# A change to a kernel

A Trainium2 kernel in raw Bass. Each change is traced through the code before it is run; then its result is given, and at the end why.

## The inputs

From the reference program:

~~~python
D_MODEL = 1024
BATCH = 1
SEQ = 1024
DEPTH = 2
DEC_BATCH = 8
DEC_SEQ = 4
PAST_LEN = 256
PAGE_SIZE = 128
N_A_LAYERS = DEPTH // 2
N_B_LAYERS = DEPTH - N_A_LAYERS
D_RNN = D_MODEL
N_RG_BLOCKS = 8
RG_BLOCK = D_RNN // N_RG_BLOCKS
RG_CONV_W = 4
RG_C = 8.0
HEAD_DIM = 64
N_HEADS = D_MODEL // (2 * HEAD_DIM)
D_K = N_HEADS * 2 * HEAD_DIM
D_V = N_HEADS * 2 * HEAD_DIM
ATTN_SCALE = HEAD_DIM ** -0.5
D_FF = 3 * D_MODEL
FFN_CONV_W = 3
N_BUCKETS = 32
MAX_DISTANCE = 128
Q_BLOCK = 128
EPS = 1e-6
NEG_INF = -1e30
kernel_name = 'yoco_rglru_diffattn_step'
~~~

The reference program's inputs, by name, type and shape:

~~~text
x_prompt: float32 [1, 1024, 1024]
x_sample: float32 [8, 4, 1024]
state_rglru_h: float32 [1, 8, 1024]
state_rglru_conv: float32 [1, 8, 3, 1024]
state_ffn_conv: float32 [2, 8, 2, 6144]
cache_k: float32 [20, 128, 8, 2, 64]
cache_v: float32 [20, 128, 8, 128]
page_table: int32 [8, 2]
rel_bias: float32 [32, 8]
norm_mix: float32 [2, 1024]
norm_ffn: float32 [2, 1024]
final_norm: float32 [1024]
rg_w_in: float32 [1, 1024, 2048]
rg_conv_w: float32 [1, 4, 1024]
rg_conv_b: float32 [1, 1024]
rg_w_a: float32 [1, 8, 128, 128]
rg_b_a: float32 [1, 1024]
rg_w_x: float32 [1, 8, 128, 128]
rg_b_x: float32 [1, 1024]
rg_lambda: float32 [1, 1024]
rg_w_out: float32 [1, 1024, 1024]
kv_norm: float32 [1024]
w_kv: float32 [1024, 2048]
attn_w_q: float32 [1, 1024, 1024]
lam_q1: float32 [1, 64]
lam_k1: float32 [1, 64]
lam_q2: float32 [1, 64]
lam_k2: float32 [1, 64]
attn_subln: float32 [1, 128]
attn_w_o: float32 [1, 1024, 1024]
ffn_w_up: float32 [2, 1024, 6144]
ffn_conv_w: float32 [2, 3, 6144]
ffn_conv_b: float32 [2, 6144]
ffn_w_down: float32 [2, 3072, 1024]
~~~

## The kernel

This version passes the check below. Parts that the changes do not touch are left out, as marked.

~~~python
from contextlib import ExitStack
import numpy as np
import concourse.bass as bass
from concourse import mybir
P = 128
D = 1024
KT = D // P
SEQ = 1024
NB, NS = 8, 4
TS = NB * NS
T = SEQ + TS
NCH = 3
# ... lines 13 to 17 left out
NH = 8
HD = 64
DFF = 3072
FT = DFF // P
GROUPS = FT // 2
# ... lines 23 to 31 left out
F_UNITS = 6 * GROUPS
# ... lines 33 to 41 left out
F_ACCS = 12 * GROUPS
# ... lines 43 to 49 left out
def down_acc(a, g, o):
    return a + 4 + g * 12 + (4 if g < GROUPS - 1 else 0) + o
def accs_after():
# ... lines 53 to 57 left out
    def ffn(a):
        r = [up_acc(a, 0, j) + 1 for j in range(4)]
        for g in range(GROUPS):
            if g + 1 < GROUPS:
# ... lines 62 to 69 left out
assert len(AFTER) == NU
# ... lines 71 to 84 left out
def program(nc, I, O, S):
# ... lines 86 to 88 left out
    with ExitStack() as ctx:
        top = [(nc.sbuf_base + 63) // 64 * 64]
        def at(name, shape, dt, offset):
            assert offset + 4 * int(np.prod(shape[1:])) <= nc.sbuf_usable_end, name
# ... lines 93 to 151 left out
        def region(lo, hi):
            o = [lo]
            def place(name, shape, dt=F32):
                t = at(name, shape, dt, o[0])
                o[0] += (4 * int(np.prod(shape[1:])) + 31) // 32 * 32
                assert o[0] <= hi, name
# ... lines 158 to 192 left out
        PS = ctx.enter_context(nc.psum_tensor("psum", [P, 8, 512], F32))
# ... lines 194 to 222 left out
        split_done = sem("split_done")
        s_done, ttr_done, nm_ready, e_done, wc_done, wt_done, wt_read, pv_done, o_read = (
            sem(n) for n in ("s_done", "ttr_done", "nm_ready", "e_done", "wc_done", "wt_done",
                             "wt_read", "pv_done", "o_read"))
        osq_done, var_done, std_done, on_done, ot_done, ot_read = (
            sem(n) for n in ("osq_done", "var_done", "std_done", "on_done", "ot_done", "ot_read"))
        pages_in, pg_in, sb_in = sem("pages_in"), sem("pg_in"), sem("sb_in")
        qp_done, ss_done, snm_done, sexp_done, spn_done, st_done, sc1_done, sw_done, so_done, so_read = (
            sem(n) for n in ("qp_done", "ss_done", "snm_done", "sexp_done", "spn_done", "st_done",
                             "sc1_done", "sw_done", "so_done", "so_read"))
        sosq_done, sored_done, sostd_done, son_done, ot_full = (
            sem(n) for n in ("sosq_done", "sored_done", "sostd_done", "son_done", "ot_full"))
        rg_out = sem("rg_out")
        y_out = sem("y_out")
        dve_step, act_step = sem("dve_step"), sem("act_step")
        TILES = (0, 1, 2, 3, 4, 5, 6, 7)
        SAMPLE_STEP = (1, 9)
        SQUARE_STEP = {11: 0, 3: -1}
# ... lines 241 to 254 stand in the diff
        def one(e):
            return slice(e, e + 1) if isinstance(e, int) else bass.ds(e, 1)
        def some(e, n):
            return slice(e, e + n) if isinstance(e, int) else bass.ds(e, n)
        block = ctx.enter_context(nc.Block())
        def col(c, n=None):
            return COL[:, c:c + 1] if n is None else COL[:, bass.ds(n + c, 1)]
        def as_acc(line):
            return line.rearrange("p (c t) -> p c t", c=NCH)
        def acc(a):
            s = a % 2
            return PS[:, 3 * s:3 * s + 3, 0:CH]
        def tile(region, k, i=None, m=1):
            if i is None:
                return region[:, k, :]
            return region[:, bass.ds(i * m + k, 1), :].rearrange("p a t -> p (a t)")
        def samples(line, hist):
            return line[:, hist + SEQ:hist + SEQ + NB * (hist + NS)].rearrange(
                "p (b s) -> p b s", b=NB)
        def val(base, i=None, m=0):
            return base if i is None else i * m + base
        def wait_acc(eng, a, i=None, m=0):
            eng.wait_ge(acc_done, val(a + 1, i, m))
        def wait_read(eng, a, i=None, m=0):
            eng.wait_ge(acc_free[a % 2], val(a // 2 + 1, i, m // 2))
        def wait_room(eng, a, i=None, m=0):
            if a >= 2:
# ... lines 282 to 306 stand in the diff
            sp.dma_start(COL[:, :], I["columns"]).then_inc(c_in, 16)
            load_weights(0, 0)
            load_weights(1, 1)
            pairs(2, U_O)
            def head(s, h):
                for dst, src in ((QRAW, QT), (KRAW, KTR)):
                    sp.dma_start(dst[s][:, :], src[:, bass.ds(h, 1), 0:SEQ].rearrange(
                        "p a t -> p (a t)")).then_inc(head_in[s], 16)
            def strip(s, h):
                line = S["line"][bass.ds(h, 1), P - 1:P - 1 + P * (LINE - 1)]
                sp.dma_start(BIAS[:, s], line.rearrange("h (p m) -> p (h m)", m=LINE - 1)[:, 0:SEQ]
                             ).then_inc(bias_in[s], 16)
            def pages(j, i=None):
                for g in range(NPG):
                    c = j * NPG + g
                    at_ = slice(c, c + 1) if i is None else bass.ds(i * (2 * NPG) + c, 1)
                    page = sp.value_load(PT[0:1, at_], min_val=0, max_val=NPOOL - 1)
                    sp.dma_start(KC[:, g], I["cache_k"][bass.ds(page, 1)].rearrange(
                        "n d h s -> d (n h) s")).then_inc(pg_in, 16)
                    sp.dma_start(VC[:, g], I["cache_v"][bass.ds(page, 1)].rearrange(
                        "n s h e -> s (n h) e")).then_inc(pg_in, 16)
            for s in range(2):
                sp.wait_ge(vt_out[s], 16 * (KT // 2))
            sp.wait_ge(vts_done, KT)
            wait_read(sp, A_Q)
            head(0, 0)
            wait_read(sp, A_Q + KT - 2)
            wait_read(sp, A_Q + KT - 1)
            sp.wait_ge(line_out, 16)
            strip(0, 0)
            sp.dma_start(PT[:, :], I["page_table"]).then_inc(pages_in, 16)
            head(1, 1)
            strip(1, 1)
            for r in range(2 * NS):
                off = REL0 - PAST - r % NS
                sp.dma_start(SBI[r * NH:(r + 1) * NH, :], S["line"][:, off:off + NKEY]
# ... lines 343 to 349 stand in the diff
                    sp.wait_ge(ttr_done, i * 32 + (2 + (s + 1) * 16))
                    head(s, i * 2 + (2 + s))
                    strip(s, i * 2 + (2 + s))
            sp.wait_ge(so_done, NB - 1)
            pages(NB - 1)
            sp.wait_ge(so_read, NB)
            pairs(U_O, NU)
            for k in range(KT):
                sp.wait_ge(yt_done, k + 1)
                sp.dma_start(O["y"][:, k, :], Y[:, k, :]).then_inc(y_out, 16)
            sp.wait_ge(y_out, 16 * KT)
            sp.wait_ge(rg_out, 32)
            sp.wait_ge(k_out, 16)
            for s in range(2):
                sp.wait_ge(vt_out[s], 16 * (KT // 2))
                sp.wait_ge(FS[s]["tail_out"], 16)
        @block.gpsimd
        def _(pool):
# ... lines 368 to 372 left out
                               base=0, pattern=[[-1, P]], channel_multiplier=1).then_inc(pool_const, 1)
            def split(u, used, i=None, m=0, stride=0):
                s = u % 2
                if used:
                    pool.wait_ge(acc_done, val(used, i, stride))
                pool.wait_ge(w_in[s], val(16 * (u // 2 + 1), i, 8 * m))
                pool.tensor_tensor(CARRY[:, 0:1], EPSC[:, :], EPSC[:, :], ALU.add)
                pool.tensor_scalar(WHI[:, s], WRAW[:, s], 1.0, 0.0, ALU.mult, ALU.add
                                   ).then_inc(w_hi, 1)
                pool.wait_ge(w_hi, val(u + 1, i, m))
                pool.tensor_tensor(WLO[:, s], WRAW[:, s], WHI[:, s].bitcast(F32), ALU.subtract
                                   ).then_inc(w_lo, 1)
            def straight(lo, hi):
                for u in range(lo, hi):
                    split(u, AFTER[u - 2] if u >= 2 else 0)
            def turns(u0, m, n):
                stride = AFTER[u0 + m] - AFTER[u0]
# ... lines 390 to 396 stand in the diff
                n = (GROUPS - 2) // 2
                straight(u0, u0 + 6)
                turns(u0 + 6, 12, n - 1)
                straight(u0 + 6 + 12 * (n - 1), u0 + F_UNITS)
            straight(0, 6)
            turns(6, 6, KT // 2 - 1)
            straight(U_OUT, U_OUT + 2)
            turns(U_OUT + 2, 2, KT // 2 - 1)
# ... lines 405 to 411 stand in the diff
                    for raw, high in ((QRAW, QHI), (KRAW, KHI)):
                        pool.tensor_scalar(high[s][:, :], raw[s][:, :], 1.0, 0.0, ALU.mult, ALU.add
                                           ).then_inc(split_done, 1)
                    pool.wait_ge(split_done, hp * 8 + (4 * s + 2))
                    for raw, high, low in ((QRAW, QHI, QLO), (KRAW, KHI, KLO)):
                        pool.tensor_tensor(low[s][:, :], raw[s][:, :], high[s][:, :].bitcast(F32),
                                           ALU.subtract).then_inc(split_done, 1)
            straight(U_O, U_O + 2)
            turns(U_O + 2, 2, KT // 2 - 1)
            ffn(U_F1)
        @block.tensor
        def _(pe):
            def product(s, k, a, hi, lo, start, stop):
                for w, r, first, final in ((WHI, hi, True, False), (WLO, hi, False, False),
                                           (WHI, lo, False, True)):
                    for c in range(NCH):
                        last = pe.matmul(PS[:, 3 * (a % 2) + c, 0:CH], w[:, s, k, :],
                                         r[:, c * CH:(c + 1) * CH],
                                         start=start and first, stop=stop and final)
                return last
            def unit(u, a, i=None, m=0, stride=0, lows=None, release=False):
                pe.wait_ge(w_lo, val(u + 1, i, m))
# ... lines 434 to 436 left out
                        pe.wait_ge(nlo_done, lows + k + 1)
                    last = product(u % 2, k, a, XNH[:, k, :], XNL[:, k, :], k == 0, k == KT - 1)
                    if release and k < KT - 1:
                        last.then_inc(xn_free, 1)
                last.then_inc(acc_done, 1)
            def norm_sum(r, a):
                pe.wait_ge(sum_done, KT * (r + 1))
                if a is not None:
                    wait_room(pe, a)
                pe.matmul(PS[:, 3, 0:TS], ONES[:, :], Z[2][:, SEQ:T], start=True, stop=True
                          ).then_inc(sum_mm, 1)
                pe.matmul(PS[:, 6, :], ONES[:, :], Z[2][:, 0:512], start=True, stop=True)
                pe.matmul(PS[:, 7, :], ONES[:, :], Z[2][:, 512:SEQ], start=True, stop=True
                          ).then_inc(sum_mm, 1)
                pe.wait_ge(root_done, 2 * r + 1)
            def plain(u0, a0, lows, norm=None, release=False):
                unit(u0, a0, lows=lows)
# ... lines 454 to 460 stand in the diff
                unit(u0 + KT - 1, a0 + KT - 1, release=release)
            def bias_line():
                pe.wait_ge(tab_in, 32)
                pe.wait_ge(dve_const, 1)
                lw = LINE // NCH
                for c in range(NCH):
                    last = pe.matmul(PS[0:NH, 3 + c, 0:lw], TAB[:, :], HOT[:, c * lw:(c + 1) * lw],
                                     start=True, stop=True)
                last.then_inc(line_mm, 1)
                pe.wait_ge(line_read, 1)
            def rg(j, i=None, lows=None):
                u, a = U_RG + 3 * j, A_RG + 4 * j
                unit(u, a, i, 6, 8, lows)
                if lows is not None:
                    norm_sum(0, None)
                    bias_line()
                unit(u + 1, a + 1, i, 6, 8)
                pe.wait_ge(w_lo, val(u + 3, i, 6))
                pe.wait_ge(xcl_ready, val(j + 1, i, 2))
                for g in range(2):
                    wait_room(pe, a + 2 + g, i, 8)
                    product((u + 2) % 2, g, a + 2 + g, XCH[:, :], XCL[:, :], True, True
                            ).then_inc(acc_done, 1)
# ... lines 484 to 490 stand in the diff
                pe.wait_ge(w_lo, U_OUT + j + 1)
                wait_room(pe, A_OUT + j)
                for k in range(KT - 1):
                    if j == 0:
                        pe.wait_ge(nlo_done, KT + k + 1)
                    product(j, k, A_OUT + j, XNH[:, k, :], XNL[:, k, :], k == 0, False)
            pe.wait_ge(nlo_done, 2 * KT)
# ... lines 498 to 504 stand in the diff
            unit(U_OUT + KT - 1, A_OUT + KT - 1, release=True)
            def ffn(l, u0, a0, lows, norm):
                def up(u, a, i=None, lows=None):
                    for j in range(4):
                        unit(u + j, a + j, i, 12, 24, lows if j == 0 else None)
                        if lows is not None and j == 0:
                            norm_sum(norm, a + 1)
                def down(u, a, g, i=None):
                    pe.wait_ge(FS[l]["hl_ready"], val(2 * g + 2, i, 4))
                    for o in range(KT):
                        s = (u + o // 4) % 2
                        if o % 4 == 0:
                            pe.wait_ge(w_lo, val(u + o // 4 + 1, i, 12))
                        wait_room(pe, a + o, i, 24)
                        for t in range(2):
                            h = 2 * (g % 2) + t
                            last = product(s, 2 * (o % 4) + t, a + o, HHI[:, h, :], HLO[:, h, :],
# ... lines 522 to 528 stand in the diff
                g = GROUPS - 1
                u = u0 + 4 + 6 * (g - 1)
                up(u, up_acc(a0, g, 0))
                down(u + 4, down_acc(a0, g - 1, 0), g - 1)
                down(u + 6, down_acc(a0, g, 0), g)
            ffn(0, U_F0, A_F0, 2 * KT, 1)
            plain(U_K, A_K, 3 * KT, norm=2)
            def v_back(j, i=None):
                wait_read(pe, A_V + j, i, 2)
                for b in range(KT):
                    if b % 4 == 0:
                        pe.wait_ge(vtr_read, val(2 * j + b // 4 + 1, i, 4))
                    last = pe.transpose(PS[:, 6 + b // 4, (b % 4) * P:(b % 4 + 1) * P],
                                        Z[j % 2][:, b * P:(b + 1) * P], IDENT[:, :])
# ... lines 543 to 549 stand in the diff
            unit(U_V + KT - 1, A_V + KT - 1, release=True)
            v_back(KT - 2)
            unit(U_Q, A_Q, lows=4 * KT)
            v_back(KT - 1)
            pe.wait_ge(vts_done, KT)
            pe.wait_ge(vtr_read, 2 * KT + 2)
            for h in range(NH):
                last = pe.transpose(PS[0:TS, 6 + h // 4, (h % 4) * P:(h % 4 + 1) * P],
# ... lines 558 to 564 stand in the diff
            wait_read(pe, A_Q + KT - 1)
            pe.wait_ge(vtr_read, 2 * KT + 3)
            def sample_scores(j, hp):
                pe.wait_ge(pg_in, hp * 128 + 64 * (j + 1))
                pe.wait_ge(qp_done, hp * 2 + (j + 1))
                if j or not isinstance(hp, int):
                    pe.wait_ge(ot_read, hp * 4 + (1 if j else -1))
                for h in range(NH):
                    pe.matmul(PS[0:SROWS, 7, 0:PAST], QP[:, h * SROWS:(h + 1) * SROWS],
                              KC[:, :, h, :], start=(h == 0), stop=(h == NH - 1))
                for h in range(NH):
                    last = pe.matmul(PS[0:SROWS, 7, PAST:PAST + TS],
                                     QP[:, h * SROWS:(h + 1) * SROWS], KTR[:, h, SEQ:T],
                                     start=(h == 0), stop=(h == NH - 1))
                last.then_inc(ss_done, 1)
            def sample_transposes(j, hp):
                pe.wait_ge(spn_done, hp * 2 + (j + 1))
                for g in range(NPG):
                    pe.transpose(PS[:, 7, g * P:(g + 1) * P], SPR[:, g * P:(g + 1) * P],
                                 IDENT[:, :])
                pe.transpose(PS[0:TS, 7, NPG * P:(NPG + 1) * P], SPR[:, PAST:PAST + TS],
                             IDENT[:, :]).then_inc(st_done, 1)
            def sample_outputs(j, hp, blocks):
                pe.wait_ge(sw_done, hp * 2 + (j + 1))
                for g in blocks:
                    for h in range(NH):
                        v = VC[:, g, h, :] if g < NPG else VS[:, h, :]
# ... lines 592 to 597 left out
            def turn(hp, first=False, tail=False):
                for t in range(9 if tail else 16):
# ... lines 600 to 616 left out
                    if live(v, first, tail):
# ... lines 618 to 624 left out
                    if live(v, first, tail):
# ... lines 626 to 644 left out
                    if t in OUT_STEP and live(OUT_STEP[t][0], first, tail):
# ... lines 646 to 654 left out
            turns_of(pe, turn)
# ... lines 656 to 664 left out
        def _(act):
# ... lines 666 to 704 left out
                lw = LINE // NCH
                act.activation(BLN[:, :].rearrange("h (c n) -> h c n", c=NCH), PS[0:NH, 3:6, 0:lw],
                               ACT.Copy).then_inc(line_read, 1)
                act.wait_ge(line_read, 1)
                act.dma_start(S["line"].rearrange("h (p i) -> h p i", p=P),
                              BLN[:, :].unsqueeze(1).to_broadcast([NH, P, LINE])
                              ).then_inc(line_out, 16)
            act.wait_ge(c_in, 16)
            for k in range(KT):
                act.wait_ge(x_in[k], 16)
                high(C_GMIX0, k)
                square(0, k)
            act.wait_ge(c_in, 16)
            step(act.activation(SPT[:, 0], COL[:, C_LAM:C_LAM + KT], ACT.Abs))
            act.activation(SPT[:, 1], SPT[:, 0], ACT.Exp, scale=-1.0).then_inc(act_const, 1)
            act.wait_ge(dve_const, 4)
            act.activation(NLAM[:, 0:2], NLAM[:, 0:2], ACT.Exp).then_inc(act_const, 1)
            root(0)
# ... lines 723 to 729 stand in the diff
                               ).then_inc(rec_state, 1)
                act.wait_ge(xc_ready, n + 1)
                act.activation(XCH[:, :], Z[0][:, 0:T], ACT.Copy).then_inc(xch_ready, 1)
                wait_read(act, A_RG + 1, n, 4)
                act.activation(Z[5][:, 0:T], Z[5][:, 0:T], ACT.Gelu_apprx_tanh
                               ).then_inc(gel_ready, 1)
                wait_acc(act, A_RG + 2, n, 4)
                act.activation(as_acc(Z[6][:, 0:T]), acc(A_RG + 2), ACT.Tanh, scale=0.5,
                               bias=HBA[:, bass.ds(n, 1)]).then_inc(acc_free[(A_RG + 2) % 2], 1)
                act.wait_ge(y_done, n + 1)
                wait_read(act, A_RG + 2, n, 4)
                act.activation(Z[2][:, 0:T], Z[6][:, 0:T], ACT.Tanh, scale=SP2[:, bass.ds(n, 1)],
                               bias=SP2[:, bass.ds(n, 1)]).then_inc(s_ready, 1)
                wait_acc(act, A_RG + 3, n, 4)
                act.activation(as_acc(Z[1][:, 0:T]), acc(A_RG + 3), ACT.Tanh, scale=0.5,
                               bias=HBX[:, bass.ds(n, 1)]).then_inc(acc_free[(A_RG + 3) % 2], 1)
                act.activation(Z[3][:, 0:T], Z[6][:, 0:T], ACT.Exp, scale=SPM[:, bass.ds(n, 1)],
                               bias=SPM[:, bass.ds(n, 1)])
# ... lines 748 to 755 left out
            def ffn(l, a0):
                q = FS[l]
                def up(g, i=None):
                    for t in range(2):
                        f = 2 * g + t
                        for v in range(2):
                            n = 2 * f + v
                            if n >= 2:
                                act.wait_ge(q["u_used"], val(n - 1, i, 8))
                            src = (FST[:, v * FT + f] if i is None else
                                   FST[:, bass.ds(i * 4 + (v * FT + f), 1)].rearrange(
                                       "p a b s -> p (a b) s"))
                            act.activation(samples(Z[4 + v], FW - 1)[:, :, 0:FW - 1], src, ACT.Copy
                                           ).then_inc(q["u_state"], 1)
                        act.wait_ge(q["gc_ready"], val(f + 1, i, 4))
                        act.activation(Z[1][:, 0:T], Z[1][:, 0:T], ACT.Gelu_apprx_tanh
                                       ).then_inc(q["gg_ready"], 1)
                        act.wait_ge(q["hf_ready"], val(f + 1, i, 4))
                        if g >= 2:
                            wait_acc(act, down_acc(a0, g - 2, KT - 1), i, 24)
                        act.activation(HHI[:, f % 4, :], Z[2][:, 0:T], ACT.Copy
# ... lines 777 to 783 stand in the diff
                act.wait_ge(q["u_used"], 4 * GROUPS)
                act.dma_start(O["ffn_conv"][l], FTAIL[:, :, :, :]).then_inc(q["tail_out"], 16)
            norm_after_units(1, A_OUT, C_GFFN0, 0)
            act.wait_ge(fst_in, 16)
            ffn(0, A_F0)
            for k in range(KT):
                wait_read(act, down_acc(A_F0, GROUPS - 1, k))
                high(C_GKV, k)
            for k in range(KT):
                square(2, k)
            root(2)
            act.dma_start(S["x"], X[:, :, :]).then_inc(x_out, 16)
            wait_read(act, A_K + KT - 2)
            wait_read(act, A_K + KT - 1)
            act.dma_start(O["k"], KTR[:, :, :]).then_inc(k_out, 16)
            def v_out(j, i=None):
                wait_read(act, A_V + j, i, 2)
                act.activation(VTS[:, j, :] if i is None else
                               VTS[:, bass.ds(i * 2 + j, 1), :].rearrange("p a t -> p (a t)"),
                               Z[j % 2][:, SEQ:T], ACT.Copy).then_inc(vts_done, 1)
                dst = (O["v"][:, j, :] if i is None else
# ... lines 805 to 811 stand in the diff
            for k in range(KT):
                if k < KT - 1:
                    act.wait_ge(xn_free, KT - 1 + k + 1)
                else:
                    wait_acc(act, A_V + KT - 1)
                high(C_GMIX1, k)
            v_out(KT - 1)
            act.wait_ge(k_out, 16)
            def turn(hp, first=False, tail=False):
                for t in range(9 if tail else 16):
                    if not tail:
                        s, i = t // 8, TILES[t % 8]
                        for c in range(2):
                            act.wait_ge(nm_ready, hp * 32 + (2 * t + c + 1))
                            pr = PR[c][:, t % (4 - 2 * c), 0:(i + 1) * P]
                            act.activation(pr, pr, ACT.Exp, bias=MX[:, t % 4, 2 + c:3 + c],
                                           accum_out=SSUM[:, s, c, i:i + 1]).then_inc(e_done, 1)
                    v = t - 2
                    if live(v, first, tail):
                        n = TILES[v % 8] + 1
                        act.wait_ge(wt_done, hp * 16 + (v + 1))
                        if v >= 2 or not first:
# ... lines 834 to 854 left out
                    if t in SQUARE_STEP and live(SQUARE_STEP[t], first, tail):
# ... lines 856 to 859 left out
                    if t in VAR_STEP and live(VAR_STEP[t], first, tail):
# ... lines 861 to 863 left out
                    if t in OUT_STEP and live(OUT_STEP[t][0], first, tail):
# ... lines 865 to 869 left out
            turns_of(act, turn)
# ... lines 871 to 886 left out
            for k in range(KT):
                wait_read(act, down_acc(A_F1, GROUPS - 1, k))
# ... lines 889 to 891 left out
        def _(dve):
# ... lines 893 to 965 left out
            dve.wait_ge(act_const, 1)
            E, TT, W2, PP = SPT[:, 1], SPT[:, 2], SPT[:, 3], SPT[:, 0]
            step(dve.tensor_scalar(TT, E, 2.0, None, ADD))
            step(dve.reciprocal(TT, TT))
            step(dve.tensor_tensor(TT, TT, E, MUL))
            step(dve.tensor_tensor(W2, TT, TT, MUL))
            step(dve.tensor_scalar(PP, W2, 1.0 / 17, None, MUL))
            for d in (15, 13, 11, 9, 7, 5, 3):
                step(dve.scalar_tensor_tensor(PP, PP, 1.0 / d, W2, ADD, MUL))
            step(dve.scalar_tensor_tensor(PP, PP, 1.0, TT, ADD, MUL))
            step(dve.tensor_scalar(W2, COL[:, C_LAM:C_LAM + KT], -2.0, 0.0, MUL, ALU.max))
            step(dve.scalar_tensor_tensor(SP2[:, :], PP, 4.0, W2, MUL, ADD))
            dve.tensor_scalar(SPM[:, :], SP2[:, :], -2.0, None, MUL).then_inc(scal_done, 1)
            dve.wait_ge(act_const, 2)
            step(dve.tensor_tensor(NLAM[:, 2:3], NLAM[:, 1:2], NLAM[:, 0:1], SUB))
            step(dve.tensor_scalar(NLAM[:, 3:4], NLAM[:, 2:3], LAM_INIT, None, SUB))
            step(dve.tensor_copy(CROW[NS * NH:SROWS, :], NLAM[NS * NH:SROWS, 3:4]))
# ... lines 983 to 990 stand in the diff
                dve.wait_ge(rec_state, n + 1)
                wait_read(dve, A_RG, n, 4)
                taps = [col(C_RGW + j * KT, n) for j in range(RW)]
                conv_first(REC, S_, taps, col(C_RGB, n), RW - 1)
                conv_last(REC, S_, XC, taps, RW - 1, xc_ready)
                dve.tensor_copy(RTAIL[:, bass.ds(n, 1), 0, :].rearrange("p a s -> p (a s)"),
                                REC[:, SEQ:SEQ + RW - 1])
                dve.tensor_copy(RTAIL[:, bass.ds(n, 1), 1:NB + 1, :].rearrange("p a b s -> p (a b) s"),
                                samples(REC, RW - 1)[:, :, NS:NS + RW - 1]).then_inc(rec_used, 1)
                dve.wait_ge(xch_ready, n + 1)
                dve.wait_ge(xc_ready, n + 1)
                dve.tensor_tensor(XCL[:, :], XC[:, 0:T], XCH[:, :].bitcast(F32), SUB
                                  ).then_inc(xcl_ready, 1)
                evac(A_RG + 1, G_[:, 0:T], n, 4)
                wait_read(dve, A_RG + 3, n, 4)
                step(dve.scalar_tensor_tensor(TI[:, 0:T], TI[:, 0:T], 1.0, XC[:, 0:T], ADD, MUL))
                dve.wait_ge(sqrt_ready, n + 1)
                step(dve.scalar_tensor_tensor(SQ[:, 0:T], A_[:, 0:T], 1.0, SQ[:, 0:T], ADD, MUL))
                step(dve.scalar_tensor_tensor(SQ[:, 0:T], SQ[:, 0:T], 0.5, TI[:, 0:T], MUL, MUL))
                dve.tensor_scalar(SQ[:, 0:1], TI[:, 0:1], 0.5, None, MUL)
                first = A_[:, SEQ:T:NS]
                step(dve.tensor_tensor(T8[:, :], first,
                                       H0[:, bass.ds(n, 1), :].rearrange("p a b -> p (a b)"), MUL))
                step(dve.tensor_tensor(SQ[:, SEQ:T:NS], SQ[:, SEQ:T:NS], T8[:, :], ADD))
                dve.memset(A_[:, 0:1], 0.0)
                step(dve.memset(first, 0.0))
                step(dve.tensor_tensor_scan(S_[:, 0:T], A_[:, 0:T], SQ[:, 0:T], 0.0, MUL, ADD))
                dve.tensor_copy(HTAIL[:, bass.ds(n, 1), 0:1].rearrange("p a b -> p (a b)"),
                                S_[:, SEQ - 1:SEQ])
                dve.tensor_copy(HTAIL[:, bass.ds(n, 1), 1:NB + 1].rearrange("p a b -> p (a b)"),
# ... lines 1021 to 1027 stand in the diff
                    add_to_x(a0 + k, k)
                    add_square(r, k)
                for k in range(KT - 1):
                    low(m, gain, k)
                add_to_x(a0 + KT - 1, KT - 1)
                low(m, gain, KT - 1)
                add_square(r, KT - 1)
                inverse(r)
            norm_after_units(1, A_OUT, 2, C_GFFN0)
            def ffn(l, a0):
                q = FS[l]
                def taps(g, t, v, i):
                    c = C_FW + l * NFC + v * FT + 2 * g + t
                    return [col(c + j * 2 * FT, None if i is None else i * 4) for j in range(FW + 1)]
                def arrived(g, t, v, i):
                    n = 2 * (2 * g + t) + v
                    if n >= 2:
                        dve.wait_ge(q["u_used"], val(n - 1, i, 8))
                    a = up_acc(a0, g, 2 * t + v)
                    evac_line(a, Z[4 + v], FW - 1, i, 24)
                    dve.wait_ge(q["u_state"], val(n + 1, i, 8))
                    wait_read(dve, a, i, 24)
                    f = 2 * g + t
                    if v:
                        dve.wait_ge(q["vc_ready"], val(f + 1, i, 4))
                    elif f:
                        dve.wait_ge(q["hf_ready"], val(f, i, 4))
# ... lines 1055 to 1069 left out
                def gated(f, i):
                    dve.wait_ge(q["vc_ready"], val(f + 1, i, 4))
                    if f:
                        dve.wait_ge(q["hl_ready"], val(f, i, 4))
                    dve.wait_ge(q["gg_ready"], val(f + 1, i, 4))
                    dve.tensor_tensor(Z[2][:, 0:T], Z[0][:, 0:T], Z[1][:, 0:T], MUL
                                      ).then_inc(q["hf_ready"], 1)
                def low_h(f, i):
                    dve.wait_ge(q["hh_ready"], val(f + 1, i, 4))
                    dve.wait_ge(q["hf_ready"], val(f + 1, i, 4))
                    dve.tensor_tensor(HLO[:, f % 4, :], Z[2][:, 0:T], HHI[:, f % 4, :].bitcast(F32),
                                      SUB).then_inc(q["hl_ready"], 1)
                def group(g, i=None):
                    f = 2 * g
                    def outs(lo, hi):
                        if g:
                            for o in range(lo, hi):
                                add_to_x(down_acc(a0, g - 1, o), o, i, 24)
                    convolved(g, 0, 0, i)
                    convolved(g, 0, 1, i)
                    gated(f, i)
                    low_h(f, i)
                    convolved(g, 1, 0, i)
                    arrived(g, 1, 1, i)
                    w = taps(g, 1, 1, i)
                    conv_first(Z[5], Z[6], w, w[FW], FW - 1)
                    outs(0, 1)
                    conv_last(Z[5], Z[6], Z[1], w, FW - 1, q["gc_ready"])
                    tails(g, 1, 1, i)
                    outs(1, 3)
                    gated(f + 1, i)
                    outs(3, 4)
                    low_h(f + 1, i)
                    outs(4, KT)
# ... lines 1104 to 1114 stand in the diff
                add_to_x(down_acc(A_F0, GROUPS - 1, k), k)
                if k:
                    low(3, C_GKV, k - 1)
            low(3, C_GKV, KT - 1)
# ... lines 1119 to 1125 stand in the diff
            def v_line(j, i=None):
                if j >= 2:
                    dve.wait_ge(vtr_done, val(2 * j - 2, i, 4))
                    dve.wait_ge(vts_done, val(j - 1, i, 2))
                    dve.wait_ge(vt_out[j % 2], val(16 * (j // 2), i, 16))
                evac(A_V + j, Z[j % 2][:, 0:T], i, 2)
            def v_rows(j, i=None):
                at_ = slice(j, j + 1) if i is None else bass.ds(i * 2 + j, 1)
                for b in range(2):
                    dve.wait_ge(vtr_done, val(2 * j + b + 1, i, 4))
                    dve.tensor_copy(V[:, at_, 4 * b:4 * b + 4, :].rearrange("p a t e -> p (a t) e"),
                                    PS[:, 6 + b, :].rearrange("p (t e) -> p t e", t=4)
# ... lines 1138 to 1144 stand in the diff
            v_rows(KT - 4)
            v_line(KT - 2)
            v_rows(KT - 3)
            for k in range(KT - 1):
                low(4, C_GMIX1, k)
            v_line(KT - 1)
            low(4, C_GMIX1, KT - 1)
            v_rows(KT - 2)
            v_rows(KT - 1)
            dve.wait_ge(vtr_done, 2 * KT + 1)
            dve.tensor_copy(VS[:, :, :].rearrange("p (b h) e -> p b h e", b=2),
# ... lines 1156 to 1162 stand in the diff
                                             as_acc(RINV[:, :]), MUL, MUL
                                             ).then_inc(acc_free[(A_Q + s) % 2], 1)
            wait_acc(dve, A_Q + KT - 1)
            step(dve.memset(SMK[:, :], NEG))
            step(dve.memset(QP[:, :], 0.0))
            step(dve.memset(SPR[:, :], 0.0))
            dve.wait_ge(sb_in, 16 * 2 * NS)
            step(dve.tensor_copy(SMK[:, :].rearrange("p (q x) -> p q x", q=NB)[:, :, 0:NS],
                                 SBI[:, PAST:NKEY].unsqueeze(1).to_broadcast([SROWS, NB, NS])))
            def sample_queries(j, hp):
                for c in range(2):
                    q = slice(c * HD, (c + 1) * HD)
                    last = dve.tensor_copy(
                        QP[q, :].rearrange("p (h x) -> p h x", x=SROWS + 1)[
                            :, :, c * NS * NH:(c + 1) * NS * NH:NH],
                        QT[q, :, some(hp * (2 * NS) + (SEQ + NS * j), NS)])
                last.then_inc(qp_done, 1)
            def sample_maxima(j, hp):
# ... lines 1181 to 1202 left out
            def turn(hp, first=False, tail=False):
                for t in range(9 if tail else 16):
# ... lines 1205 to 1208 left out
                    if live(v, first, tail):
                        h = v // 8
                        dve.wait_ge(pv_done, hp * 16 + (v + 1))
                        if v % 8 == 0 and not first:
# ... lines 1213 to 1215 left out
                    if not tail:
# ... lines 1217 to 1220 left out
                        if t >= 2 or not first:
# ... lines 1222 to 1235 left out
                    if live(v, first, tail):
# ... lines 1237 to 1239 left out
                        if v > 0 or not first:
# ... lines 1241 to 1252 left out
                                sample_maxima(j, hp)
                            if t == SAMPLE_STEP[j] + 1:
                                sample_weights(j, hp)
                            if t == SAMPLE_STEP[j] + 3:
                                sample_combine(j, hp)
                    if t in VAR_STEP and live(VAR_STEP[t], first, tail):
                        h = VAR_STEP[t]
                        dve.wait_ge(osq_done, hp * 2 + (h + 1))
                        step(dve.tensor_reduce(SM[:, 0], OQS[:, :, :], X_AXIS, ADD))
                        s0 = SSUM[:, h % 2, 0, :]
                        step(dve.tensor_tensor(SM[:, 1], s0, s0, MUL))
                        dve.scalar_tensor_tensor(SM[:, 1], SM[:, 1], P * EPS, SM[:, 0], MUL, ADD
                                                 ).then_inc(var_done, 1)
                    if t in SCALE_STEP and live(SCALE_STEP[t], first, tail):
                        h = SCALE_STEP[t]
                        dve.wait_ge(std_done, hp * 2 + (h + 1))
                        step(dve.reciprocal(SM[:, 2], SM[:, 2]))
# ... lines 1270 to 1277 stand in the diff
            dve.wait_ge(ot_full, 1)
            lows(5, OT)
            dve.wait_ge(x_back, 16)
            norm_after_units(3, A_O, 6, C_GFFN1)
            ffn(1, A_F1)
            for k in range(KT):
                add_to_x(down_acc(A_F1, GROUPS - 1, k), k)
                add_square(4, k)
            inverse(4)
            for k in range(KT):
                dve.scalar_tensor_tensor(Y[:, k, :], X[:, k, :], col(C_GOUT + k), RINV[:, :],
                                         MUL, MUL).then_inc(yt_done, 1)
_OUTPUTS = {
    "y": (P, KT, T), "rg_h": (P, KT, NB + 1), "rg_conv": (P, KT, NB + 1, RW - 1),
    "ffn_conv": (2, P, 2 * FT, NB + 1, FW - 1), "k": (P, KT, T), "v": (P, KT, T),
}
def _tiles(a, rest=()):
# ... lines 1295 to 1299 left out
def _ffn_units(up, down):
    u = _weight_units(up)
    d = down.reshape(GROUPS, 2, P, 2, 4, P).transpose(0, 3, 2, 4, 1, 5).reshape(GROUPS, 2, P, KT, P)
    ups = [np.stack([u[f], u[FT + f]]) for f in range(FT)]
    parts = [ups[0], ups[1]]
    for g in range(GROUPS):
        if g + 1 < GROUPS:
# ... lines 1307 to 1363 left out
    I = {k: nc.dram_tensor(f"in_{k}", v.shape, dt.from_np(v.dtype), kind="ExternalInput").ap()
         for k, v in inputs.items()}
    O = {k: nc.dram_tensor(f"out_{k}", s, dt.float32, kind="ExternalOutput").ap()
         for k, s in _OUTPUTS.items()}
    S = {k: nc.dram_tensor(f"scratch_{k}", s, dt.float32, kind="Internal").ap()
         for k, s in {"x": (P, KT, T), "line": (NH, P * LINE)}.items()}
# ... lines 1370 to 1384 left out
~~~

## The check

Each version is built for the chip and then run in the instruction-level simulator with its race detector on. The run must end, and the outputs must be finite and agree with the reference within bounds. A version can fail by a data race, a semaphore race, a deadlock, NaN or inf, wrong values, a read of memory that it has not written, or a refusal by the build. The simulator fills memory that was never written with NaN and refuses most reads of bytes that still belong to an earlier tile.

## Change 1, to the kernel above

~~~diff
--- before.py
+++ after.py
@@ -241,14 +241,10 @@
         VAR_STEP = {12: 0, 4: -1}
         SCALE_STEP = {13: 0, 5: -1}
         OUT_STEP = {15: (0, 0), 0: (-2, 1), 7: (-1, 0), 8: (-1, 1)}
-        def turns_of(eng, turn, enter=None, leave=None):
+        def turns_of(eng, turn):
             turn(0, first=True)
-            with eng.Fori(1, NH // 2) as hp:
-                if enter:
-                    enter(hp)
+            for hp in range(1, NH // 2):
                 turn(hp)
-                if leave:
-                    leave()
             turn(NH // 2, tail=True)
         def live(v, first, tail):
             return not tail if v >= 0 else not first
@@ -282,25 +278,18 @@
                 wait_read(eng, a - 2, i, m)
         class Steps:
             def __init__(self, eng, s):
-                self.eng, self.s, self.n, self.i, self.per = eng, s, 0, None, 0
+                self.eng, self.s, self.n = eng, s, 0
             def __call__(self, ins):
                 ins.then_inc(self.s, 1)
                 self.n += 1
-                self.eng.wait_ge(self.s, val(self.n, self.i, self.per))
-            def enter(self, i, per, first=0):
-                self.n -= per * first
-                self.start, self.i, self.per, self.first = self.n, i, per, first
-            def leave(self, end):
-                assert self.n == self.start + self.per, (self.n - self.start, self.per)
-                self.n = self.start + self.per * end
-                self.i = None
+                self.eng.wait_ge(self.s, self.n)
         @block.sync
         def _(sp):
             def load_weights(s, u):
                 sp.dma_start(WRAW[:, s], I["w"][bass.ds(u, 1)].rearrange("u p k f -> p (u k) f")
                              ).then_inc(w_in[s], 16)
             def pairs(lo, hi):
-                with sp.Fori(lo // 2, hi // 2) as i:
+                for i in range(lo // 2, hi // 2):
                     for s in range(2):
                         sp.wait_ge(w_lo, i * 2 + s - 1)
                         load_weights(s, i * 2 + s)
@@ -343,7 +332,7 @@
                              ).then_inc(sb_in, 16)
             sp.wait_ge(pages_in, 16)
             pages(0)
-            with sp.Fori(0, NH // 2 - 1) as i:
+            for i in range(0, NH // 2 - 1):
                 for s in range(2):
                     sp.wait_ge(so_done, i * 2 + (1 + s))
                     pages(1 + s, i)
@@ -390,7 +379,7 @@
                 used = [AFTER[u0 + j - 2] for j in range(m)]
                 assert m % 2 == 0 and all(AFTER[u0 + j + i * m - 2] == used[j] + i * stride
                                           for i in range(n) for j in range(m))
-                with pool.Fori(0, n) as i:
+                for i in range(0, n):
                     for j in range(m):
                         split(u0 + j, used[j], i, m, stride)
             def ffn(u0):
@@ -405,7 +394,7 @@
             ffn(U_F0)
             straight(U_K, U_K + 2)
             turns(U_K + 2, 2, KT * 3 // 2 - 1)
-            with pool.Fori(0, NH // 2) as hp:
+            for hp in range(0, NH // 2):
                 for s in range(2):
                     pool.wait_ge(head_in[s], hp * 32 + 32)
                     pool.tensor_tensor(CARRY[:, 0:1], EPSC[:, :], EPSC[:, :], ALU.add)
@@ -454,7 +443,7 @@
                 if norm is not None:
                     norm_sum(norm, a0 + 1)
                 unit(u0 + 1, a0 + 1)
-                with pe.Fori(0, KT // 2 - 2) as i:
+                for i in range(0, KT // 2 - 2):
                     for s in range(2):
                         unit(u0 + 2 + s, a0 + 2 + s, i, 2, 2)
                 unit(u0 + KT - 2, a0 + KT - 2)
@@ -484,7 +473,7 @@
             pe.wait_ge(pool_const, 4)
             rg(0, lows=0)
             rg(1)
-            with pe.Fori(0, KT // 2 - 1) as i:
+            for i in range(0, KT // 2 - 1):
                 rg(2, i)
                 rg(3, i)
             for j in range(2):
@@ -498,7 +487,7 @@
             for j in range(2):
                 k = KT - 1
                 product(j, k, A_OUT + j, XNH[:, k, :], XNL[:, k, :], False, True).then_inc(acc_done, 1)
-            with pe.Fori(0, KT // 2 - 2) as i:
+            for i in range(0, KT // 2 - 2):
                 for s in range(2):
                     unit(U_OUT + 2 + s, A_OUT + 2 + s, i, 2, 2)
             unit(U_OUT + KT - 2, A_OUT + KT - 2)
@@ -522,7 +511,7 @@
                                            t == 0, t == 1)
                         last.then_inc(acc_done, 1)
                 up(u0, a0, lows=lows)
-                with pe.Fori(0, (GROUPS - 2) // 2) as i:
+                for i in range(0, (GROUPS - 2) // 2):
                     for g in range(2):
                         up(u0 + 4 + 6 * g, up_acc(a0, g + 1, 0), i)
                         down(u0 + 8 + 6 * g, down_acc(a0, g, 0), g, i)
@@ -543,7 +532,7 @@
                     if b % 4 == 3:
                         last.then_inc(vtr_done, 1)
             unit(U_V, A_V)
-            with pe.Fori(0, KT // 2 - 1) as i:
+            for i in range(0, KT // 2 - 1):
                 for s in range(2):
                     unit(U_V + 1 + s, A_V + 1 + s, i, 2, 2)
                     v_back(s, i)
@@ -558,7 +547,7 @@
                                     VTS[:, h, :], IDENT[:, :])
             last.then_inc(vtr_done, 1)
             unit(U_Q + 1, A_Q + 1)
-            with pe.Fori(0, KT // 2 - 1) as i:
+            for i in range(0, KT // 2 - 1):
                 for s in range(2):
                     unit(U_Q + 2 + s, A_Q + 2 + s, i, 2, 2)
             wait_read(pe, A_Q + KT - 2)
@@ -723,7 +712,7 @@
             bias_line()
             act.wait_ge(rst_in, 32)
             act.wait_ge(scal_done, 1)
-            with act.Fori(0, KT) as n:
+            for n in range(0, KT):
                 act.wait_ge(rec_used, n + 1)
                 act.activation(samples(Z[4], RW - 1)[:, :, 0:RW - 1],
                                RST[:, bass.ds(n, 1)].rearrange("p a b s -> p (a b) s"), ACT.Copy
@@ -777,7 +766,7 @@
                                        ).then_inc(q["hh_ready"], 1)
                 for g in range(3):
                     up(g)
-                with act.Fori(0, (GROUPS - 4) // 2) as i:
+                for i in range(0, (GROUPS - 4) // 2):
                     for g in (3, 4):
                         up(g, i)
                 up(GROUPS - 1)
@@ -805,7 +794,7 @@
                        O["v"][:, bass.ds(i * 2 + j, 1), :].rearrange("p a t -> p (a t)"))
                 act.dma_start(dst, Z[j % 2][:, 0:T]).then_inc(vt_out[j % 2], 16)
             act.wait_ge(FS[0]["tail_out"], 16)
-            with act.Fori(0, KT // 2 - 1) as i:
+            for i in range(0, KT // 2 - 1):
                 for j in range(2):
                     v_out(j, i)
             v_out(KT - 2)
@@ -983,8 +972,7 @@
             inverse(0)
             dve.wait_ge(line_out, 16)
             dve.wait_ge(rst_in, 32)
-            with dve.Fori(0, KT) as n:
-                step.enter(n, 10)
+            for n in range(0, KT):
                 dve.wait_ge(y_done, n + 1)
                 REC, XC, TI, SQ, A_, S_, G_ = Z[4], Z[0], Z[1], Z[2], Z[3], Z[6], Z[5]
                 evac_line(A_RG, REC, RW - 1, n, 4)
@@ -1021,7 +1009,6 @@
                                 S_[:, SEQ + NS - 1:T:NS])
                 dve.wait_ge(gel_ready, n + 1)
                 dve.tensor_tensor(tile(Y, 0, n), S_[:, 0:T], Z[5][:, 0:T], MUL).then_inc(y_done, 1)
-                step.leave(KT)
             lows(1, Y)
             def norm_after_units(r, a0, m, gain):
                 for k in range(KT - 1):
@@ -1104,11 +1091,9 @@
                 step(dve.memset(Z[4][:, 0:FW - 1], 0.0))
                 step(dve.memset(Z[5][:, 0:FW - 1], 0.0))
                 group(0)
-                with dve.Fori(0, (GROUPS - 2) // 2) as i:
-                    step.enter(i, 16)
+                for i in range(0, (GROUPS - 2) // 2):
                     group(1, i)
                     group(2, i)
-                    step.leave((GROUPS - 2) // 2)
                 group(GROUPS - 1)
             ffn(0, A_F0)
             for k in range(KT):
@@ -1119,7 +1104,7 @@
             for k in range(KT):
                 add_square(2, k)
             inverse(2)
-            with dve.Fori(0, KT // 2) as i:
+            for i in range(0, KT // 2):
                 for s in range(2):
                     evac(A_K + s, tile(KTR, s, i, 2), i, 2)
             dve.wait_ge(FS[0]["tail_out"], 16)
@@ -1138,7 +1123,7 @@
                                     ).then_inc(vtr_read, 1)
             v_line(0)
             v_line(1)
-            with dve.Fori(0, KT // 2 - 2) as i:
+            for i in range(0, KT // 2 - 2):
                 for j in range(2):
                     v_rows(j, i)
                     v_line(j + 2, i)
@@ -1156,7 +1141,7 @@
                             PS[0:TS, 6:8, :].rearrange("p b (h e) -> p b h e", h=4)
                             ).then_inc(vtr_read, 1)
             dve.wait_ge(x_out, 16)
-            with dve.Fori(0, KT // 2) as i:
+            for i in range(0, KT // 2):
                 for s in range(2):
                     wait_acc(dve, A_Q + s, i, 2)
                     dve.scalar_tensor_tensor(as_acc(tile(QT, s, i, 2)), acc(A_Q + s), HD ** -0.5,
@@ -1270,8 +1255,7 @@
                         dve.tensor_tensor(OQ[:, h % 2, :, :], OQ[:, h % 2, :, :],
                                           SM[:, 2].unsqueeze(2).to_broadcast([P, 8, P]), MUL
                                           ).then_inc(on_done, 1)
-            turns_of(dve, turn, lambda hp: step.enter(hp, 16 * 2 + 2 * 3 + 2 * 3, 1),
-                     lambda: step.leave(NH // 2))
+            turns_of(dve, turn)
             dve.wait_ge(sostd_done, 1)
             step(dve.reciprocal(OSQ[:, :, :], OSQ[:, :, :]))
             dve.tensor_tensor(OSM[:, :, :], OSM[:, :, :], OSQ[:, :, :], MUL).then_inc(son_done, 1)
~~~

### Trace

1. The hunks, in order.
 - `turns_of`: `eng.Fori(1, NH // 2)` becomes `for hp in range(1, NH // 2)`, and the enter/leave hooks go. This affects PE, ACT and DVE `turn`.
 - `Steps`: `enter`, `leave`, `i` and `per` go, and the wait is on `self.n`. Semaphores `dve_step` and `act_step`.
 - SP: `pairs` (`w_lo`, `w_in`, `WRAW`) and the pages/head/strip loop (`so_done`, `ttr_done`, `pg_in`, `KC`, `VC`).
 - Pool: `turns` (`WHI`, `WLO`) and the head split loop (`split_done`, `head_in`).
 - PE: `plain`, `rg`, U_OUT, `ffn`, U_V, U_Q (accumulators, `acc_done`).
 - ACT: the recurrence loop, `ffn` and `v_out`.
 - DVE: the recurrence loop, `ffn` groups, A_K, the V lines, A_Q and the attention turns.
 Every loop index changes from a runtime value to a Python int.

2. Step counts. In the old recurrence loop, with start n0, the wait in trip i for the q-th step was `i * 10 + n0 + q`, and `leave(KT)` set n0 + 80. In the new form trip 0 reaches n0+10, trip 3 ends at n0+40 and trip 7 at n0+80. The removed assertion, which the passing code satisfies, fixes ten steps per trip. The `ffn` loop has (12-2)//2 = 5 trips of 16, so it ends at n0+80 both ways. For attention, `first=1` subtracted 44 so that hp=1 began at the current n; the plain counter gives the same. The values are identical.

3. Does index 0 now take a "no index" branch? `val` tests `if i is None`, as do `tile`, `v_rows`, `v_out`, `pages`, `col` and `taps`. With i=0, `tile(KTR, 0, 0, 2)` gives `bass.ds(0, 1)`, a form already built with ints by `load_weights(0, 0)` and `head(0, 0)`. With `n=0`, `col(c, 0)` uses `bass.ds(c, 1)`. None of these treats 0 as None, so this closes.

4. Weight loops. `pairs(2, U_O)` has i from 1. At i=1 the wait is `w_lo` ≥ 1 for s=0 and 2 for s=1, the same numbers as before. Pool `turns(6, 6, 3)` waits `w_in[s]` ≥ 16*(u//2+1) + 48*i, e.g. u=6: 64, 112, 160. PE `unit` waits `w_lo` ≥ u+1+m*i. The unrolled stream issues the same instructions with constants, so slots u%2 alternate as before.

5. Accumulators. `rg(2, i)` and `rg(3, i)`, i = 0..2, use a = A_RG+8 plus 8i. `acc(a)` takes its slot from a%2 of the base, and strides 2, 8 and 24 are even, so the slot agrees. `wait_room` tests the base a, not i. No change.

6. Page loop on SP. i = 0..2 covers pages 1..6, with `pages(0)` and `pages(7)` outside. `at_` for i=2, j=2, NPG=2 (256/128), starts at 8+4 = 12 = 6*2, correct. The `value_load` calls written out go from 8 (2 + 4 + 2) to 16. No printed line bounds the registers, so no fault rests on that.

7. Are there places that ask whether the index is a Python int? `one` and `some` do: `slice(e, e + 1) if isinstance(e, int) else bass.ds(e, 1)`. Both branches name the same elements, so the int branch is harmless.

8. The other such place is `sample_scores`: `if j or not isinstance(hp, int): pe.wait_ge(ot_read, hp * 4 + (1 if j else -1))`. Before, hp=0 in the first turn was an int, and j=0 correctly skipped a wait of -1. In the loop hp was a runtime value, so j=0 waited for `ot_read` ≥ 3, 7, 11 at hp = 1, 2, 3. Now hp is the int 1, 2 or 3 and j=0 is falsy, so the condition is false. These three waits disappear. For j=1 the wait stays at 4hp+1.

9. What did the wait protect? Right after it the PE writes `PS[0:SROWS, 7, 0:PAST]` with `start=(h == 0)`, then columns PAST on of the same bank 7. `sample_transposes` also writes bank 7. The name and its partner `ot_done` point to the output transposes and their read from PSUM. The lines that increment `ot_read` are left out. Counts can still be tested: at j=1 of hp=0, 1 is needed; at j=0 of hp=1, 3; at j=1, 5. One consistent reading is a read after each sample transpose (two per turn) plus one output read at t=0 and one at t=8 (`OUT_STEP` 0 and 8). That yields 1, then 2 and 3, then 4 and 5. On it the lost wait at hp=1 covers the t=0 output read, just before the sample step at `SAMPLE_STEP[0]` = 1.

10. Does another wait in `sample_scores` stand in? `pg_in` ≥ 128hp + 64 is met by page DMAs. SP issues those after `so_done`, a PE-side count for the previous sample's outputs, which says nothing of a later output read. `qp_done` ≥ 2hp+1 comes from `sample_queries` on DVE, which writes `QP` from `QT`. If DVE were the reader of the output transposes and the read preceded `sample_queries` in its stream, that could order it; the call site and the reader are left out. The explicit wait at -1 for the loop trips shows that these two were not meant to carry it.

11. Does PE order help? The Trainium skill's PSUM page says engines touching one bank and quadrant at once collide, reads against TensorE writes included, and must be semaphore-guarded by bank. PE's own order covers only PE writes, not another engine's read. The PE writes partitions from 0 with SROWS rows, inside the quadrants a full-height output transpose occupies. The remaining waits of PE `turn` at t=0 and t=1 are in left-out lines, so an incidental ordering cannot be wholly excluded.

12. Remaining hunks. The Pool head loop has hp = 0..3, waiting `head_in[s]` ≥ 32, 64, 96, 128 and `split_done` ≥ 8hp+2 and 8hp+6, unchanged. DVE `v_rows`/`v_line` for i = 0, 1 wait `vtr_done` ≥ 2j+1+4i, unchanged. ACT `ffn` has i = 0..3 over groups 3..10, unchanged. `leave` and `enter` have no remaining printed user.

13. Weighing. Most of the unrolling is exact. The exception is `not isinstance(hp, int)`, which silently drops three waits on `ot_read` before TensorE overwrites bank 7. With the prior read still possibly under way and nothing printed that orders it, the race detector should report PE's write of bank 7 against that read at hp=1. Wrong values would be the later consequence. No count is lost, so no deadlock follows. The forecast is a data race on PSUM bank 7.

Verdict before the run: it fails with a data race (chance of passing: 9 in 100).

### Result

The version failed with a data race.

~~~text
PsumBankConflict: PSUM bank conflict (core 0): PE WRITE(psum) and the earlier Activation READ(psum) both use PSUM bank 7, partitions 0-31, and nothing orders them: the earlier instruction is Activation instruction #338 and engine PE is only synchronized with Activation instructions through #337.
Prior Instruction I-20239 : ACT Activation wait:S[ot_done]>=2 out=[dt.float32@o_t_94_set+512:[[8448, 128], [1, 512]]] in=[dt.float32@psum_set+3584:[[4096, 128], [1, 512]], 0, dt.float32@subln_scaled_67_set:[[1, 128], [1, 1]], 0] func=ActivationFunctionType.Copy  update:S[ot_read]++1
Current Instruction I-11991 :  PE Matmult wait:S[qp_done]>=3 out=[dt.float32@psum_set+3584:[[4096, 64], [1, 256]]] in=[dt.float32@k_pages_122_set:[[2048, 128], [1024, 2], [1, 128]], dt.float32@q_padded_124_set:[[520, 128], [1, 64]]] start_tensor_calc=True stop_tensor_calc=False tile_size=(128, 64) tile_position=(0, 0) 
~~~

## Trying a fix

Step 8 found it: PE's `qp_done` wait of 3 marks `hp` = 1, `j` = 0, where `ot_read` ≥ 3 vanished; ACT #338 still reads bank 7. The guard must test the value of `hp`; `one` and `some` are harmless.

~~~diff
--- before.py
+++ after.py
@@ -557,5 +557,5 @@
                 pe.wait_ge(pg_in, hp * 128 + 64 * (j + 1))
                 pe.wait_ge(qp_done, hp * 2 + (j + 1))
-                if j or not isinstance(hp, int):
+                if j or hp:
                     pe.wait_ge(ot_read, hp * 4 + (1 if j else -1))
                 for h in range(NH):
~~~

The new guard restores the waits for 3, 7 and 11 at `j` = 0 and still skips the wait for -1 at `hp` = 0. These counts were reached before the change, so a new deadlock is unlikely. `hp` = 4 occurs only in the tail, which likely issues no sample scores. The remaining risk is a similar type test in a left-out line, or a later fault that this race hid. Chance of passing: 90 in 100.

The patched version passed the check.

The pass confirms that the three restored waits order the read and that no deadlock or hidden fault follows in the check; the patched version was not run on a chip. The patch cures the fault and adds no order the passing kernel lacked. It gives up no unrolled loop, only the overlap that was the race. That the tail issues no sample scores was a guess at left-out lines. No printed line shows another place to mend.

## Why change 1 failed

A PE write to a PSUM bank must be ordered after another engine's earlier read of it in the same quadrant. Before the change, the type of a `Fori` index made the guard in `sample_scores` true at `j` = 0, and the wait on `ot_read` gave that order. With a Python index the guard is false at `j` = 0.

The Trainium skill's PSUM page says that a TensorE write and a ScalarE read in one bank and quadrant at once raise `PSUM_COLLISION` and that the colliding read mostly gets wrong data.

The trace in hindsight. Step 8 decided it, and its three counts recount correctly.

Step 9's count was a guess over left-out lines. It takes the entries of `OUT_STEP` whose second number is 1, at t=0 and t=8, and with two sample reads per turn it fits the waits, which grow by four. The result shows an Activation read of bank 7 that raises `ot_read`, which agrees with that reading but does not prove the whole count.

Step 5 is false in "use a = A_RG+8 plus 8i" for `rg(3, i)`, which uses A_RG+12 plus 8i; the parity is the same.

Step 12 gives only the first of the V waits: `v_rows` with b = 1 and `v_line(j + 2, i)` wait for `vtr_done` ≥ 2j+2+4i, which is unchanged too.

Steps 10 and 11 left other orderings open because of left-out lines. The result settles them: the reader is Activation, and neither `qp_done` nor another PE wait ordered it.

To carry over. When a `Fori` is unrolled into a Python `range`, look for every `isinstance(..., int)` test on the index and recount the waits it emits, since a guard meant to single out the first turn can then drop waits in all the others.
